# A change to a kernel

A Trainium2 kernel in Tile. Each change is traced through the code before it is run; then its result is given, and at the end why.

## The inputs

From the reference program:

~~~python
D_MODEL = 1024
BATCH = 1
SEQ = 1024
DEPTH = 2
GRID_W = 64
CTX_LEN = 256
N_GROUPS = 4
GROUP_HEADS = 4
GROUP_WIDTH = D_MODEL // N_GROUPS
HEAD_DIM = GROUP_WIDTH // GROUP_HEADS
D_MIX = N_GROUPS * GROUP_WIDTH
A_KV_HEADS = 2
B_KV_HEADS = 2
Q_BLOCK = 128
WINDOW = 128
WIN_BLOCK = 128
MLSTM_CHUNK = 64
NA_KH = 8
NA_KW = 16
D_FF = ((8 * D_MODEL // 3 + 127) // 128) * 128
CONV_W = 3
ROPE_THETA = 10000.0
EPS = 1e-6
NEG_INF = -1e30
SPLIT_SIZES = (GROUP_WIDTH, A_KV_HEADS * HEAD_DIM, A_KV_HEADS * HEAD_DIM,
               GROUP_WIDTH, B_KV_HEADS * HEAD_DIM, B_KV_HEADS * HEAD_DIM,
               GROUP_WIDTH, GROUP_WIDTH, GROUP_WIDTH, GROUP_WIDTH, 4 * GROUP_HEADS,
               GROUP_WIDTH, GROUP_WIDTH, GROUP_WIDTH)
D_IN = sum(SPLIT_SIZES)
kernel_name = 'hybrid_parallel_heads_dit_block'
_drawn_inputs = setup_inputs
def setup_inputs(seed: int = 0) -> dict:
    key = jax.random.key(seed)
    ks = jax.random.split(key, 24)
    nrm = jax.random.normal
    f32 = jnp.float32
    gate_noise = 0.1 * nrm(ks[10], (DEPTH, 4, GROUP_HEADS), f32)
    forget_bias = jnp.linspace(3.0, 6.0, GROUP_HEADS, dtype=f32)
    gate_bias = gate_noise + jnp.array([0.0, 1.0, 0.0, 1.0], f32)[None, :, None] * forget_bias[None, None, :]
    return {
        'x': nrm(ks[0], (BATCH, SEQ, D_MODEL), f32),
        'c': nrm(ks[1], (BATCH, D_MODEL), f32),
        'ctx': nrm(ks[2], (BATCH, CTX_LEN, D_MODEL), f32),
        'c_ctx': nrm(ks[3], (D_MODEL,), f32),
        'w_mod': nrm(ks[4], (DEPTH, D_MODEL, 6 * D_MODEL), f32) * (0.5 * D_MODEL ** -0.5),
        'b_mod': 0.02 * nrm(ks[5], (DEPTH, 6 * D_MODEL), f32),
        'g_norm1': 1.0 + 0.05 * nrm(ks[6], (DEPTH, D_MODEL), f32),
        'g_norm2': 1.0 + 0.05 * nrm(ks[7], (DEPTH, D_MODEL), f32),
        'w_in': nrm(ks[8], (DEPTH, D_MODEL, D_IN), f32) * D_MODEL ** -0.5,
        'a_q_gain': 1.0 + 0.05 * nrm(ks[9], (DEPTH, HEAD_DIM), f32),
        'a_k_gain': 1.0 + 0.05 * nrm(ks[11], (DEPTH, HEAD_DIM), f32),
        'b_sink': 0.5 * nrm(ks[12], (DEPTH, GROUP_HEADS), f32),
        'c_gate_bias': gate_bias.reshape(DEPTH, 4 * GROUP_HEADS),
        'd_rel_bias': 0.2 * nrm(ks[13], (DEPTH, GROUP_HEADS, 2 * NA_KH - 1, 2 * NA_KW - 1), f32),
        'g_group': 1.0 + 0.05 * nrm(ks[14], (DEPTH, D_MIX), f32),
        'w_out': nrm(ks[15], (DEPTH, D_MIX, D_MODEL), f32) * D_MIX ** -0.5,
        'w_up': nrm(ks[16], (DEPTH, D_MODEL, 2 * D_FF), f32) * D_MODEL ** -0.5,
        'conv_w': nrm(ks[17], (DEPTH, CONV_W, 2 * D_FF), f32) * CONV_W ** -0.5,
        'conv_b': 0.02 * nrm(ks[18], (DEPTH, 2 * D_FF), f32),
        'w_down': nrm(ks[19], (DEPTH, D_FF, D_MODEL), f32) * D_FF ** -0.5,
        'g_final': 1.0 + 0.05 * nrm(ks[20], (D_MODEL,), f32),
    }
def setup_inputs(seed=0):
    import zlib
    import numpy as np
    out = dict(_drawn_inputs(seed))
    spreads = {}
    factors = {'a_q_gain': 8.0, 'a_k_gain': 8.0, 'b_sink': 8.0, 'd_rel_bias': 4.971, 'conv_b': 5.552}
    for name, (base, spread) in spreads.items():
        noise = np.random.default_rng([zlib.crc32(name.encode()), seed]).standard_normal(out[name].shape)
        drawn = base * np.exp(spread * noise) if base else spread * noise
        out[name] = __import__('jax').numpy.asarray(drawn.astype(out[name].dtype))
    for name, factor in factors.items():
        out[name] = (out[name] * factor).astype(out[name].dtype)
    return out
~~~

## The kernel

This version passes the check below. Parts that the changes do not touch are left out, as marked.

~~~python
from contextlib import ExitStack
import numpy as np
import concourse.bass as bass
import concourse.tile as tile
from concourse import mybir
F32 = mybir.dt.float32
F32R = mybir.dt.float32r
BF16 = mybir.dt.bfloat16
AF = mybir.ActivationFunctionType
ALU = mybir.AluOpType
PSUM = bass.MemoryType.PSUM
AX = mybir.AxisListType
P = 128
D = 1024
KD = 8
NCTX = 256
NLAT = 1024
NTOK = NCTX + NLAT
NT = NTOK // P
HD = 64
# ... lines 21 to 33 left out
class Net:
# ... lines 35 to 38 left out
    def sb(self, stack, name, bufs=1, side=None):
        return stack.enter_context(self.tc.tile_pool(name=name, bufs=bufs, side=side, reuse_waits="tile"))
    def ps(self, stack, name, bufs=1):
        return stack.enter_context(self.tc.tile_pool(name=name, bufs=bufs, space=PSUM, reuse_waits="tile"))
    def split(self, hi, lo, src):
        nc = self.nc
        nc.scalar.copy(out=hi, in_=src)
        nc.vector.tensor_tensor(out=lo, in0=src, in1=f32v(hi), op=ALU.subtract)
    def mm3(self, out, terms):
        nc = self.nc
        n = len(terms)
        for i, ((lh, ll), (rh, rl)) in enumerate(terms):
            nc.tensor.matmul(out, lh, rh, start=(i == 0), stop=False)
            nc.tensor.matmul(out, lh, rl, start=False, stop=False)
            nc.tensor.matmul(out, ll, rh, start=False, stop=(i == n - 1))
    def build(self):
        nc, a = self.nc, self.a
        with ExitStack() as st:
            self.const = c = self.sb(st, "const")
            self.vecp = self.sb(st, "vec", bufs=2)
            self.ident = c.tile([P, P], F32, name="ident")
            nc.sync.dma_start(self.ident, a["ident"])
            self.ii = c.tile([P, HD], F32, name="ii")
            nc.sync.dma_start(self.ii, a["ii"])
            self.ones = c.tile([P, P], F32, name="ones")
# ... lines 64 to 69 stand in the diff
                self.cond_vector(s2)
            for l in range(self.layers):
                self.layer(l)
            self.final()
    def dram(self):
        tc = self.tc
        self.sA_qk = tc.dram_tile([NT, P, 6, 2, HD], F32, name="sA_qk")
        self.sA_v = tc.dram_tile([NT, P, P], F32, name="sA_v")
        self.sB_qk = tc.dram_tile([NT, P, 6, 2, HD], F32, name="sB_qk")
        self.sB_v = tc.dram_tile([NT, P, P], F32, name="sB_v")
        self.sD_qk = tc.dram_tile([NT, P, 8, 2, HD], F32, name="sD_qk")
        self.sD_v = tc.dram_tile([NT, P, 256], F32, name="sD_v")
        self.sC = tc.dram_tile([NT, P, 1024], F32, name="sC")
        self.sYC = tc.dram_tile([NT, P, 256], F32, name="sYC")
        self.sX = tc.dram_tile([P, KD, NTOK], F32, name="sX")
    def cond_vector(self, st):
        nc, a = self.nc, self.a
# ... lines 87 to 92 left out
        nc.tensor.transpose(t, row, self.ident[:16, :16])
        th = p.tile([P, 16], F32, name="cth")
        nc.scalar.activation(out=th, in_=t, func=AF.Tanh, scale=0.5)
        h = p.tile([P, 16], F32, name="chalf")
        nc.vector.tensor_scalar(h, t, 0.5, None, ALU.mult)
        nc.vector.memset(self.stat, 0.0)
        nc.vector.scalar_tensor_tensor(
            out=self.stat[:, :, 0:2].rearrange("p k v -> p v k"),
            in0=th.rearrange("p (v k) -> p v k", v=2), scalar=1.0,
            in1=h.rearrange("p (v k) -> p v k", v=2), op0=ALU.add, op1=ALU.mult)
    def vectors(self, l, st, pp, tag):
# ... lines 104 to 116 left out
        nc.tensor.transpose(t[:, 0:112], r1, self.ident[:112, :112])
        nc.tensor.transpose(t[:, 112:208], r2, self.ident[:96, :96])
        v = vp.tile([P, 208], F32, tag="vec", name="vec")
        nc.vector.tensor_copy(v, t[:, 0:208])
        for o in (24, 68, 112, 156):
            nc.vector.tensor_scalar(v[:, o + 22:o + 44], v[:, o + 22:o + 44], 0.5, None, ALU.mult)
# ... lines 123 to 127 left out
    def mod_section(self, l, sec, pool, pp, tag, modT):
# ... lines 129 to 132 left out
        for g in range(4):
            c0 = sec * 2048 + g * 512
            nc.sync.dma_start(br[32 * g:32 * g + 2, :],
                              a["b_mod"][l:l + 1, c0:c0 + 512].broadcast_to([2, 512]))
        for k in range(KD):
            w = pool.tile([P, 2048], F32, tag="wmod", name="wmod")
            nc.sync.dma_start(w, a["w_mod"][l, k * P:(k + 1) * P, sec * 2048:(sec + 1) * 2048])
            for g in range(4):
                nc.tensor.matmul(acc[32 * g:32 * g + 32, :], self.stat[:, k, :], w[:, g * 512:(g + 1) * 512],
                                 start=(k == 0), stop=(k == KD - 1), skip_group_check=True)
# ... lines 143 to 145 left out
        nc.vector.tensor_tensor(out=row, in0=acc, in1=br, op=ALU.add)
# ... lines 147 to 153 left out
    def rstd_rows(self, xs, n, p, pp, tag, dim=float(D)):
        nc = self.nc
        nb = n // P
# ... lines 157 to 159 left out
        for i in range(nb):
# ... lines 161 to 163 left out
        ms = p.tile([P, nb], F32, tag="nms", name="nms")
        nc.vector.tensor_scalar(ms, ss[:, 0:nb], 1.0 / dim, EPS, ALU.mult, ALU.add)
        rs = p.tile([P, nb], F32, tag="nrs", name="nrs")
        nc.gpsimd.tensor_tensor(rs, ms, self.mhalf[:, 0:nb], ALU.pow)
        return rs
    def norm_mod(self, xs, n, hi, lo, scale, bias, p, pp, tag):
        nc = self.nc
        nb = n // P
        rs = self.rstd_rows(xs, n, p, pp, tag)
        bc = pp.tile([P, 512], F32, tag=tag, name="rsbc")
        dg = p.tile([P, nb, P], F32, tag="ndg", name="ndg")
# ... lines 175 to 179 left out
        for k in range(KD):
            nc.scalar.activation(out=t[:, k], in_=t[:, k], func=AF.Identity, scale=scale[:, k:k + 1],
                                 bias=bias[:, k:k + 1])
        nc.scalar.copy(out=hi, in_=t)
        nc.vector.tensor_tensor(out=lo, in0=t, in1=f32v(hi), op=ALU.subtract)
    def layer(self, l):
        nc, a, tc = self.nc, self.a, self.tc
        need_ctx = l < 1
        self.l, self.need_ctx = l, need_ctx
# ... lines 189 to 202 left out
    def load_x(self, st, pp, tag):
        nc, a = self.nc, self.a
        p = self.sb(st, "xin", bufs=2)
        for i in range(NT):
            xi = p.tile([P, D], F32, tag="xi", name="xi")
            src = a["ctx"][0, i * P:(i + 1) * P] if i < 2 else a["x"][0, (i - 2) * P:(i - 1) * P]
# ... lines 209 to 220 left out
    def phase1(self, l, st, modT):
        nc, a, tc = self.nc, self.a, self.tc
        need_ctx = self.need_ctx
        hp = self.sb(st, f"hT{l}")
        wp = self.sb(st, f"win{l}", bufs=9)
        pm = self.ps(st, f"p1m{l}", bufs=3)
        self.hT = []
        with ExitStack() as s2:
# ... lines 229 to 242 left out
            for i in range(NT):
                hi = hp.tile([P, KD, P], F32R, name=f"hh{i}")
                lo = hp.tile([P, KD, P], F32R, name=f"hl{i}")
# ... lines 246 to 264 left out
    def gains(self, l, c):
# ... lines 266 to 271 left out
        for h in range(6):
            src = a["a_q_gain"] if h < 4 else a["a_k_gain"]
# ... lines 274 to 278 left out
    def proj_chunk(self, l, chunk, wp, pm, ep):
        nc, a = self.nc, self.a
        name, c0, w = chunk
        need_ctx = self.need_ctx
        W = []
        for half in range(2):
# ... lines 285 to 287 left out
            for k in range(4):
                hi = wp.tile([P, 512], F32R, tag="whi", name="whi")
                lo = wp.tile([P, 512], F32R, tag="wlo", name="wlo")
                self.split(hi[:, 0:w], lo[:, 0:w], raw[:, k, 0:w])
                W.append((hi, lo))
        for i in range(NT):
# ... lines 294 to 297 left out
            hi, lo = self.hT[i]
# ... lines 299 to 317 left out
    def out_a(self, i, ps, ep, full):
        nc = self.nc
        h0 = 0 if full else 4
        n = 6 - h0
        src = ps[:, h0 * HD:384].rearrange("p (h d) -> p h d", d=HD)
# ... lines 323 to 338 left out
        nc.scalar.copy(out=v, in_=ps[:, 384:512])
        nc.sync.dma_start(self.sA_v[i], v)
    def out_b(self, i, ps, ep, full):
        nc = self.nc
        h0 = 0 if full else 4
# ... lines 344 to 353 left out
        nc.scalar.copy(out=v, in_=ps[:, 384:512])
# ... lines 355 to 361 left out
        e = ep.tile([P, 512], F32, tag="st", name="e5")[:, 0:320].rearrange("p (h d) -> p h d", d=HD)
# ... lines 363 to 368 left out
        e = ep.tile([P, 512], F32, tag="st", name="e7")
        nc.scalar.copy(out=e[:, 0:192], in_=ps[:, 0:192])
# ... lines 371 to 376 left out
        e = ep.tile([P, 512], F32, tag="st", name="ec")
# ... lines 378 to 384 left out
        e = ep.tile([P, 512], F32, tag="st", name="ec")
# ... lines 386 to 390 left out
    def mlstm(self, l, st):
        nc, a = self.nc, self.a
        need_ctx = self.need_ctx
        cp, pp = self.cpool, self.cps
        R = 42
        rows = ((0, 10), (32, 42))
# ... lines 397 to 402 left out
        mask = cp.tile([P, 2, P], F32, tag="cmask0", name="cmask0")
        nc.sync.dma_start(mask, a["cmask"])
        maskb = cp.tile([P, 2, P], BF16, tag="cmask", name="cmask")
# ... lines 406 to 411 left out
        with ExitStack() as s2:
            rp = self.sb(s2, f"crow{l}", side="right")
            X = rp.tile([R, 8, P], F32, name="X")
# ... lines 415 to 449 left out
            ident = self.ident
            en = rp.tile([4, 4, 10], F32, name="en")
            for d, (r0, r1) in enumerate(rows):
                tp = pp.tile([P, 512], F32, tag=f"c{2 + d}", name="tp")
# ... lines 454 to 515 left out
    def mlstm_chunk(self, d, s, n, want, wk, pp, scal, decb, MM, selr, maskb, idb, C, hf):
# ... lines 517 to 525 left out
        if want:
            tp = pp.tile([P, 512], F32, tag="c2", name="tp")
            for j in range(4):
                nc.tensor.transpose(tp[:, j * P:(j + 1) * P], x[:, j * P:(j + 1) * P], self.ident)
            qk = wk.tile([P, 4, P], F32, tag="qk", name="qk")
            nc.scalar.copy(out=qk, in_=tp.rearrange("p (a b) -> p a b", a=4))
            st_ = [pp.tile([P, 512], F32, tag=f"c{3 - e}", name="st") for e in range(2)]
# ... lines 533 to 537 left out
            nc.tensor.matmul(dm, selr[:, r:r + 1].broadcast_to([106, P]), MM, start=True, stop=False)
            nc.tensor.matmul(dm, idb, maskb[:, d].unsqueeze(1).broadcast_to([P, 4, P]), start=False, stop=True)
            Dm = wk.tile([P, 4, P], F32, tag="Dm", name="Dm")
            for h in range(4):
                nc.scalar.activation(out=Dm[:, h], in_=dm[:, h * P:(h + 1) * P], func=AF.Exp,
                                     bias=scal[:, 0, h, r:r + 1])
            for e in range(2):
                De = Dm[:, e:4:2]
                nc.vector.tensor_tensor(out=De, in0=st_[e][:, 0:256].rearrange("p (a b) -> p a b", a=2), in1=De, op=ALU.mult)
# ... lines 547 to 551 left out
            if s > 0:
# ... lines 553 to 555 left out
                nc.vector.tensor_tensor(out=nd, in0=ni[:, 0:260].rearrange("p (h d) -> p h d", d=65),
                                        in1=scal[:, 1, :, r].unsqueeze(2).broadcast_to([P, 4, 65]), op=ALU.mult)
                nc.vector.tensor_tensor(out=nd, in0=nd, in1=pv4, op=ALU.add)
# ... lines 559 to 561 left out
            nc.vector.scalar_tensor_tensor(out=dd, in0=nd[:, :, 64], scalar=-1.0, in1=nd[:, :, 64],
                                           op0=ALU.mult, op1=ALU.max)
            nc.vector.tensor_tensor(out=dd, in0=dd, in1=scal[:, 2, :, r], op=ALU.max)
            nc.vector.reciprocal(dd, dd)
            ddb = dd.unsqueeze(2).broadcast_to([P, 4, HD])
            if d == 0:
                nc.vector.tensor_tensor(out=hf[:, n], in0=nd[:, :, 0:64], in1=ddb, op=ALU.mult)
            else:
# ... lines 570 to 572 left out
                nc.vector.tensor_tensor(out=y, in0=nd[:, :, 0:64], in1=ddb, op=ALU.mult)
                nc.gpsimd.tensor_tensor(y, y, hf[:, n], ALU.add)
                nc.gpsimd.tensor_scalar(th, th, 0.5, 0.5, ALU.mult, ALU.add)
                yf = y.rearrange("p h d -> p (h d)")
                nc.gpsimd.tensor_tensor(yf, yf, th, ALU.mult)
# ... lines 578 to 580 left out
        if s < NT - 1:
            kw = wk.tile([P, 4, HD], F32, tag="kw", name="kw")
            nc.vector.tensor_tensor(out=kw, in0=k, in1=scal[:, 3, :, r].unsqueeze(2).broadcast_to([P, 4, HD]), op=ALU.mult)
# ... lines 584 to 587 left out
            for h in range(4):
# ... lines 589 to 591 left out
                nc.vector.scalar_tensor_tensor(out=cs, in0=cs, scalar=decb[b:b + 64, h, r:r + 1],
                                               in1=dc[b:b + 64, o:o + 65], op0=ALU.mult, op1=ALU.add)
    def group_norm(self, y, yn, p):
# ... lines 595 to 597 left out
        nc.scalar.activation(out=sq, in_=y, func=AF.Square, accum_out=ss[:, 0:1])
        nc.vector.tensor_scalar(ss[:, 0:1], ss[:, 0:1], 1.0 / 256, EPS, ALU.mult, ALU.add)
        nc.gpsimd.tensor_tensor(ss[:, 1:2], ss[:, 0:1], self.mhalf[:, 0:1], ALU.pow)
        nc.vector.tensor_scalar(yn, y, ss[:, 1:2], None, ALU.mult)
    def phase2(self, l, modT):
        nc, a, tc = self.nc, self.a, self.tc
        self.yst = ExitStack()
        yp = self.sb(self.yst, f"y{l}")
        self.y = {}
        for i in range(NT):
            if i >= 2 or self.need_ctx:
                self.y[i] = yp.tile([P, D], F32, name=f"y{i}")
                nc.sync.dma_start(self.y[i][:, 512:768], self.sYC[i])
        self.side = iter(())
        self.attn_a(l)
        with ExitStack() as st:
            if l == 0:
                mp = self.sb(st, "wmod", bufs=2)
                mps = self.ps(st, "wmodp")
                self.modT_next = self.vecp.tile([P, 48, 2], F32, tag="modT", name="modT")
                self.side = (x for lm, sec, t in ((0, 1, modT), (0, 2, modT), (1, 0, self.modT_next),
                                                  (1, 1, self.modT_next), (1, 2, self.modT_next))
                             for x in self.mod_section(lm, sec, mp, mps, "mod", t))
            self.attn_b(l)
# ... lines 622 to 628 stand in the diff
        VS = [kp.tile([P, NT, P], F32R, name=f"vs{j}") for j in range(nkv)]
        with ExitStack() as s2:
            lp = self.sb(s2, name + "ld")
            for i0 in range(0, NT, 5):
                vt = lp.tile([P, 5, nkv, HD], F32, tag="vt", name="vt")
                nc.sync.dma_start(vt.rearrange("p n h d -> p n (h d)"), v_d[i0:i0 + 5].rearrange("n p c -> p n c"))
                for j in range(nkv):
                    self.split(VS[j][:, i0:i0 + 5, 0:64], VS[j][:, i0:i0 + 5, 64:128], vt[:, :, j])
            for i0 in range(0, NT, 4):
                n = min(4, NT - i0)
                kt = lp.tile([P, 4, nkv, P], F32, tag="kt", name="kt")
                for i in range(n):
# ... lines 641 to 869 stand in the diff
        corner = bp.tile([P, 2, HD], F32, name="corner", bufs=1)
        flip = bp.tile([P, P], F32, name="flip", bufs=1)
        nc.sync.dma_start(cmask, a["dcol"])
        nc.sync.dma_start(corner, a["dcorner"])
        nc.sync.dma_start(flip, a["flip"])
        rp = a["rpb_pad"]
        for h in range(4):
            pre = bp.tile([P, 14, HD], F32, tag="pre", name="pre")
            for rr in range(2):
# ... lines 879 to 962 stand in the diff
        self.xp = self.sb(self.xst, f"xT{l}", side="right")
        self.xT = self.xp.tile([P, KD, NTOK], F32, tag="xT", name="xT")
        nc.sync.dma_start(self.xT, self.sX)
        with ExitStack() as st:
            wp = self.sb(st, f"wo{l}")
            rp = self.sb(st, f"wor{l}", bufs=2)
            tp = self.sb(st, f"yT{l}", bufs=2)
            pm = self.ps(st, f"p3m{l}", bufs=4)
            W = []
            for k in range(KD):
                raw = rp.tile([P, D], F32, tag="raw", name="raw")
                nc.sync.dma_start(raw, a["w_out"][l, k * P:(k + 1) * P, :])
                hi = wp.tile([P, D], F32R, name=f"woh{k}")
                lo = wp.tile([P, D], F32R, name=f"wol{k}")
                self.split(hi, lo, raw)
                W.append((hi, lo))
            spans = [(2, 6), (6, 10)] + ([(0, 2)] if self.need_ctx else [])
            for i0, i1 in spans:
                n = (i1 - i0) * P
                v = 1 if i0 == 0 else 0
                yh = tp.tile([P, KD, 512], F32R, tag="yh", name="yh")
                yl = tp.tile([P, KD, 512], F32R, tag="yl", name="yl", bufs=1)
                for k in range(KD):
                    t = pm.tile([P, 512], F32, tag="yt", name="yt", bufs=2)
                    for i in range(i0, i1):
                        nc.tensor.transpose(t[:, (i - i0) * P:(i - i0 + 1) * P], self.y[i][:, k * P:(k + 1) * P], self.ident)
                    nc.scalar.activation(out=yh[:, k, 0:n], in_=t[:, 0:n], func=AF.Copy, scale=self.gg[:, k:k + 1])
                    nc.vector.scalar_tensor_tensor(out=yl[:, k, 0:n], in0=t[:, 0:n], scalar=self.gg[:, k:k + 1],
                                                   in1=f32v(yh[:, k, 0:n]), op0=ALU.mult, op1=ALU.subtract)
                for f in range(KD):
# ... lines 993 to 996 left out
                    nc.vector.scalar_tensor_tensor(out=xs, in0=o[:, 0:n], scalar=modT[:, 16 + f, v:v + 1], in1=xs,
                                                   op0=ALU.mult, op1=ALU.add)
# ... lines 999 to 1001 left out
    def mlp(self, l, modT, t0, T, v):
        nc, a = self.nc, self.a
        CH = min(512, T)
        nch = T // CH
        with ExitStack() as st:
# ... lines 1007 to 1009 left out
            with ExitStack() as s2:
                nrm = self.sb(s2, f"n2{l}{v}")
                sc2 = self.vecp.tile([P, KD, 2], F32, tag="sc2", name="sc2")
                nc.vector.scalar_tensor_tensor(out=sc2, in0=modT[:, 32:40, :], scalar=1.0,
                                               in1=self.g2.unsqueeze(2).broadcast_to([P, KD, 2]), op0=ALU.add, op1=ALU.mult)
# ... lines 1015 to 1025 left out
            def weight(src):
                raw = wp.tile([P, D], F32, tag="raw", name="raw", bufs=3)
                return raw, src
            def split_w(dram_ap, shape3):
# ... lines 1030 to 1032 left out
                hi = wp.tile([P, D], F32R, tag="hi", name="hi")
                lo = wp.tile([P, D], F32R, tag="lo", name="lo")
                self.split(hi, lo, raw)
                return hi, lo
            def up_tile(j):
                hi, lo = split_w(a["w_up"][l, :, j * P:(j + 1) * P].rearrange("(k p) f -> p k f", p=P), True)
                u = pu.tile([P, T], F32, tag="u", name="u", bufs=3)
                for c in range(nch):
                    self.mm3(u[:, c * CH:(c + 1) * CH],
                             [((hi[:, k * P:(k + 1) * P], lo[:, k * P:(k + 1) * P]), (H[c][0][:, k], H[c][1][:, k]))
                              for k in range(KD)])
                return u
            def conv(j, u, tag):
                o = up.tile([P, T], F32, tag=tag, name=tag)
                nc.scalar.activation(out=o, in_=u, func=AF.Identity, scale=self.cw[1][:, j:j + 1], bias=self.cb[:, j:j + 1])
                nc.vector.scalar_tensor_tensor(out=o[:, 1:T], in0=u[:, 0:T - 1], scalar=self.cw[0][:, j:j + 1],
                                               in1=o[:, 1:T], op0=ALU.mult, op1=ALU.add)
                nc.vector.scalar_tensor_tensor(out=o[:, 0:T - 1], in0=u[:, 1:T], scalar=self.cw[2][:, j:j + 1],
                                               in1=o[:, 0:T - 1], op0=ALU.mult, op1=ALU.add)
                return o
            for j0 in range(0, NF, 2):
                G, WD = [], []
                for j in (j0, j0 + 1):
                    cg = conv(j, up_tile(j), "cg")
                    th = up.tile([P, T], F32, tag="th", name="th")
                    nc.scalar.activation(out=th, in_=cg, func=AF.Tanh, scale=0.5)
                    nc.vector.scalar_tensor_tensor(out=cg, in0=th, scalar=1.0, in1=cg, op0=ALU.add, op1=ALU.mult)
                    cv = conv(NF + j, up_tile(NF + j), "cv")
                    nc.vector.tensor_tensor(out=cv, in0=cg, in1=cv, op=ALU.mult)
                    gh = gp.tile([P, T], F32R, tag="gh", name="gh")
                    gl = gp.tile([P, T], F32R, tag="gl", name="gl")
                    self.split(gh, gl, cv)
                    G.append((gh, gl))
                for j in (j0, j0 + 1):
                    WD.append(split_w(a["w_down"][l, j * P:(j + 1) * P, :], False))
# ... lines 1068 to 1151 left out
def kernel(**inputs):
# ... lines 1153 to 1156 left out
    aps = {n[3:-5]: nc.dram_tensor(n, v.shape, mybir.dt.from_np(v.dtype), kind="ExternalInput").ap()
           for n, v in arrays.items()}
    aps["out"] = nc.dram_tensor("out_0_dram", (1, NLAT, D), F32, kind="ExternalOutput").ap()
# ... lines 1160 to 1163 left out
~~~

## The check

Each version is built for the chip and then run in the instruction-level simulator with its race detector on. The run must end, and the outputs must be finite and agree with the reference within bounds. A version can fail by a data race, a semaphore race, a deadlock, NaN or inf, wrong values, a read of memory that it has not written, or a refusal by the build. The simulator fills memory that was never written with NaN and refuses most reads of bytes that still belong to an earlier tile. Tile gives a tile its slot at its first write; tiles of one tag take their slots in the order in which the code first writes them, while other ready work may be reordered; a deadlock over slots is found when the kernel is built.

## Change 1, to the kernel above

~~~diff
--- before.py
+++ after.py
@@ -64,6 +64,8 @@
             nc.vector.memset(self.ones, 1.0)
             self.mhalf = c.tile([P, 8], F32, name="mhalf")
             nc.vector.memset(self.mhalf, -0.5)
+            self.zero = c.tile([P, 512], F32, name="zero")
+            nc.vector.memset(self.zero, 0.0)
             self.dram()
             self.stat = c.tile([P, KD, 32], F32, name="stat")
             with ExitStack() as s2:
@@ -622,7 +624,7 @@
             self.attn_d(l)
             for _ in self.side:
                 pass
-    def load_kv(self, st, name, qk_d, v_d, nh, nkv, h0, pt):
+    def load_kv(self, st, name, qk_d, v_d, nh, nkv, h0):
         nc = self.nc
         kp = self.sb(st, name + "kv")
         KS = [kp.tile([P, NTOK], F32R, name=f"ks{j}") for j in range(nkv)]
@@ -641,229 +643,185 @@
                     nc.sync.dma_start(kt[:, i].rearrange("p h d -> p (h d)"),
                                       qk_d[i0 + i, :, h0:h0 + nkv].rearrange("p h u d -> p (h u d)"))
                 for j in range(nkv):
-                    t = pt.tile([P, 512], F32, tag="T", name="kT")
+                    t = self.asp.tile([P, 4, P], F32, tag="T", name="kT", bufs=self.t_bufs).rearrange("p a b -> p (a b)")
                     for i in range(n):
                         nc.tensor.transpose(t[:, i * P:(i + 1) * P], kt[:, i, j], self.ident)
                     o = KS[j][:, i0 * P:(i0 + n) * P]
                     nc.scalar.copy(out=o, in_=t[:, 0:n * P])
                     nc.vector.tensor_tensor(out=o[64:128], in0=t[64:128, 0:n * P], in1=f32v(o[64:128]), op=ALU.subtract)
         return KS, VS
-    def load_q(self, i, qk_d, qp, pt):
-        nc = self.nc
+    def load_q(self, i, qk_d):
+        nc = self.nc
+        qp = self.qp
         qt = qp.tile([P, 4, P], F32, tag="qt", name="qt")
         nc.sync.dma_start(qt.rearrange("p h d -> p (h d)"), qk_d[i, :, 0:4].rearrange("p h u d -> p (h u d)"))
-        t = pt.tile([P, 512], F32, tag="T", name="qT")
+        t = self.asp.tile([P, 4, P], F32, tag="T", name="qT", bufs=self.t_bufs).rearrange("p a b -> p (a b)")
         for h in range(4):
             nc.tensor.transpose(t[:, h * P:(h + 1) * P], qt[:, h], self.ident)
         QH = qp.tile([P, 4, P], F32R, tag="QH", name="QH")
         QL = qp.tile([P, 4, P], F32R, tag="QL", name="QL")
         self.split(QH, QL, t.rearrange("p (h t) -> p h t", h=4))
         return QH, QL
-    def scores(self, S, QH, QL, h, segs):
-        nc = self.nc
-        for o, K, k0, n in segs:
-            nc.tensor.matmul(S[:, o:o + n], QH[:, h], K[:, k0:k0 + n], start=True, stop=False)
-            nc.tensor.matmul(S[:, o:o + n], QL[:, h], K[:, k0:k0 + n], start=False, stop=True)
-    def transp(self, Pm, PTh, PTl, slot, blocks, pt):
-        nc = self.nc
-        i = 0
-        while i < len(blocks):
-            g = [blocks[i]]
-            while len(g) < 4 and i + len(g) < len(blocks):
-                nb = blocks[i + len(g)]
-                if nb[1] != g[0][1] or nb[2] != g[-1][2] + 1:
-                    break
-                g.append(nb)
-            rows, b0, n = g[0][1], g[0][2], len(g)
-            t = pt.tile([P, 512], F32, tag="T", name="pT")
-            for j, (c, r, b) in enumerate(g):
-                nc.tensor.transpose(t[:r, j * P:(j + 1) * P], Pm[:, c:c + r], self.ident)
-            src = t[:rows, 0:n * P].rearrange("p (j t) -> p j t", j=n)
-            self.split(PTh[:rows, b0:b0 + n, slot], PTl[:rows, b0:b0 + n, slot], src)
-            i += n
-    def finish_y(self, i, grp, Y, den, wp):
-        nc = self.nc
+    def run_jobs(self, jobs):
+        jobs[0]["one"]()
+        for j in range(len(jobs)):
+            if j + 1 < len(jobs):
+                jobs[j + 1]["one"]()
+            jobs[j]["two"]()
+            next(self.side, None)
+    def softmax_rows(self, chunks, q, init, den, width):
+        nc = self.nc
+        QH, QL, h = q
+        Pm = self.ap_.tile([P, width], F32, tag="Pm", name="Pm", bufs=4)
+        nm = self.ap_.tile([P, 4], F32, tag="nm", name="nm", bufs=4)
+        o = 0
+        for c, (K, bias) in enumerate(chunks):
+            n = K.shape[1]
+            S = self.asp.tile([P, 512], F32, tag="S", name="S", bufs=3)
+            nc.tensor.matmul(S[:, 0:n], QH[:, h], K, start=True, stop=False)
+            nc.tensor.matmul(S[:, 0:n], QL[:, h], K, start=False, stop=True)
+            nc.vector.tensor_tensor_reduce(out=Pm[:, o:o + n], in0=S[:, 0:n], in1=self.zero[:, 0:n] if bias is None else bias,
+                                           scale=-1.0, scalar=init, op0=ALU.add, op1=ALU.min, accum_out=nm[:, c:c + 1])
+            init = nm[:, c:c + 1]
+            o += n
+        nc.scalar.activation(out=Pm[:, 0:o], in_=Pm[:, 0:o], func=AF.Exp, scale=-1.0, bias=init, accum_out=den)
+        return Pm, init
+    def weigh(self, rows, groups, V):
+        nc = self.nc
+        O = self.asp.tile([P, 256], F32, tag="O", name="O", bufs=1)
+        ops = []
+        for g in groups:
+            hi = self.ap_.tile([P, 4, 2, P], F32R, tag="PTh", name="PTh", bufs=self.pt_bufs)
+            lo = self.ap_.tile([P, 4, 2, P], F32R, tag="PTl", name="PTl", bufs=self.pt_bufs)
+            for s, (Pm, col) in enumerate(rows):
+                mine = [j for j, b in enumerate(g) if b in col]
+                if not mine:
+                    continue
+                j0, j1 = mine[0], mine[-1] + 1
+                t = self.asp.tile([P, 4, P], F32, tag="T", name="pT", bufs=self.t_bufs)
+                for j in mine:
+                    nc.tensor.transpose(t[:, j], Pm[:, col[g[j]]:col[g[j]] + P], self.ident)
+                self.split(hi[:, j0:j1, s], lo[:, j0:j1, s], t[:, j0:j1])
+            for j, b in enumerate(g):
+                has = [b in col for _, col in rows]
+                s0, s1 = (0 if has[0] else 1), (2 if has[1] else 1)
+                for m in (hi, lo):
+                    ops.append((s0, s1, V[b], m[:, j, s0:s1].rearrange("p s t -> p (s t)")))
+        assert ops[0][0:2] == (0, 2)
+        for n, (s0, s1, v, m) in enumerate(ops):
+            nc.tensor.matmul(O[:, s0 * P:s1 * P], v, m, start=(n == 0), stop=(n == len(ops) - 1), skip_group_check=True)
+        return O
+    def finish_y(self, i, grp, Os, den, wp):
+        nc = self.nc
+        Y = self.asp.tile([P, 4, P], F32, tag="T", name="Y", bufs=self.t_bufs).rearrange("p a b -> p (a b)")[:, 0:256]
+        for h in range(4):
+            nc.tensor.matmul(Y[:, h * HD:(h + 1) * HD], Os[h], self.ii, start=True, stop=True)
         rd = wp.tile([P, 4], F32, tag="rd", name="rd")
         nc.vector.reciprocal(rd, den)
         yu = wp.tile([P, 256], F32, tag="yu", name="yu")
         nc.vector.tensor_tensor(out=yu.rearrange("p (h d) -> p h d", d=HD), in0=Y.rearrange("p (h d) -> p h d", d=HD),
                                 in1=rd.unsqueeze(2).broadcast_to([P, 4, HD]), op=ALU.mult)
         self.group_norm(yu, self.y[i][:, grp * 256:(grp + 1) * 256], wp)
-    def run_heads(self, jobs):
-        n = len(jobs)
-        for j in range(min(2, n)):
-            jobs[j][0]()
-        for j in range(n):
-            jobs[j][1]()
-            if j + 2 < n:
-                jobs[j + 2][0]()
-            if j:
-                jobs[j - 1][3]()
-            jobs[j][2]()
-            next(self.side, None)
-        jobs[n - 1][3]()
+    def attn_pools(self, st, name, pt_bufs):
+        self.qp = self.sb(st, name + "q", bufs=2)
+        self.wp = self.sb(st, name + "w", bufs=2)
+        self.ap_ = self.sb(st, name + "p")
+        self.asp = self.ps(st, name + "s")
+        self.pt_bufs = pt_bufs
+        self.t_bufs = 3 if self.need_ctx and name[0] in "bd" else 4
     def attn_a(self, l):
-        nc = self.nc
         with ExitStack() as st:
-            qp = self.sb(st, f"aq{l}", bufs=2)
-            wp = self.sb(st, f"aw{l}", bufs=2)
-            tp = self.sb(st, f"at{l}", bufs=2)
-            pt = self.ps(st, f"apt{l}", bufs=2)
-            po = self.ps(st, f"apo{l}", bufs=1)
-            sp = self.ps(st, f"aps{l}", bufs=1)
-            KS, VS = self.load_kv(st, f"a{l}", self.sA_qk, self.sA_v, 6, 2, 4, pt)
-            S = sp.tile([P, 2560], F32, name="S")
+            self.attn_pools(st, f"a{l}", 3)
+            KS, VS = self.load_kv(st, f"a{l}", self.sA_qk, self.sA_v, 6, 2, 4)
             jobs = []
             for i in range(0 if self.need_ctx else 2, NT):
                 t = {}
-                for h in range(4):
-                    jobs.append(self.job_a(i, h, t, S, KS, VS, qp, wp, tp, pt, po))
-            self.run_heads(jobs)
-    def job_a(self, i, h, t, S, KS, VS, qp, wp, tp, pt, po):
-        nc = self.nc
-        kv, hh = h // 2, h % 2
-        nk = NCTX if i < 2 else NTOK
-        cuts, base = ((512, 512, 256), 0) if hh == 0 else ((256, 512, 512), 1280)
-        Sh = S[:, base:base + nk]
-        def scores():
-            if h == 0:
-                t["q"] = self.load_q(i, self.sA_qk, qp, pt)
-                t["den"] = wp.tile([P, 4], F32, tag="den", name="den")
-            segs, o = [], 0
-            for n in cuts:
-                n = min(n, nk - o)
-                if n > 0:
-                    segs.append((base + o, KS[kv], o, n))
-                    o += n
-            self.scores(S, *t["q"], h, segs)
-            nm = t["nm", h] = wp.tile([P, 1], F32, tag="nm", name="nm", bufs=4)
-            nc.vector.tensor_reduce(out=nm, in_=Sh, axis=AX.X, op=ALU.max, negate=True)
-        def exps():
-            Pm = t["P", h] = wp.tile([P, NTOK], F32, tag="Pm", name="Pm", bufs=3)
-            nc.scalar.activation(out=Pm[:, 0:nk], in_=Sh, func=AF.Exp, bias=t["nm", h], accum_out=t["den"][:, h:h + 1])
-        def trans():
-            if hh == 0:
-                t["hi"] = tp.tile([P, NT, 2, P], F32R, tag="PTh", name="PTh")
-                t["lo"] = tp.tile([P, NT, 2, P], F32R, tag="PTl", name="PTl")
-            self.transp(t["P", h], t["hi"], t["lo"], hh, [(b * P, P, b) for b in range(nk // P)], pt)
-        def rest(hi=None):
-            if hh:
-                self.pv_pair(kv, [VS[kv][:, b] for b in range(nk // P)], t, po, pt, wp)
-                if kv:
-                    self.finish_y(i, 0, t["Y"], t["den"], wp)
-        return scores, exps, trans, rest
-    def pv_pair(self, kv, Vb, t, po, pt, wp):
-        nc = self.nc
-        O = po.tile([P, 256], F32, tag="O", name="O")
-        n = len(Vb)
-        for b in range(n):
-            for j, m in enumerate((t["hi"], t["lo"])):
-                nc.tensor.matmul(O, Vb[b], m[:, b].rearrange("p s t -> p (s t)"),
-                                 start=(b == 0 and j == 0), stop=(b == n - 1 and j == 1))
-        Os = wp.tile([P, 256], F32, tag="Os", name="Os")
-        nc.scalar.copy(out=Os, in_=O)
-        Yt = pt.tile([P, 512], F32, tag="T", name="Y")
-        for s in range(2):
-            nc.tensor.matmul(Yt[:, s * 64:s * 64 + 64], Os[:, s * P:(s + 1) * P], self.ii, start=True, stop=True)
-        if kv == 0:
-            t["Y"] = wp.tile([P, 256], F32, tag="Yacc", name="Yacc")
-        nc.vector.tensor_copy(t["Y"][:, kv * 128:kv * 128 + 128], Yt[:, 0:128])
+                for kv in range(2):
+                    jobs.append(self.job_ab(0, i, kv, t, KS, VS, self.sA_qk, None, None))
+            self.run_jobs(jobs)
     def attn_b(self, l):
         nc, a = self.nc, self.a
         with ExitStack() as st:
             cp = self.sb(st, f"bc{l}")
-            qp = self.sb(st, f"bq{l}", bufs=2)
-            wp = self.sb(st, f"bw{l}", bufs=2)
-            tp = self.sb(st, f"bt{l}", bufs=2)
-            pt = self.ps(st, f"bpt{l}", bufs=2)
-            po = self.ps(st, f"bpo{l}", bufs=1)
-            sp = self.ps(st, f"bps{l}", bufs=2)
+            self.attn_pools(st, f"b{l}", 3)
             mask = cp.tile([P, 384], F32, name="bmask")
             nc.sync.dma_start(mask, a["bmask"])
             sink = cp.tile([P, 4], F32, name="sink")
             nc.sync.dma_start(sink, a["b_sink"][l:l + 1, :].broadcast_to([P, 4]))
-            KS, VS = self.load_kv(st, f"b{l}", self.sB_qk, self.sB_v, 6, 2, 4, pt)
+            nsink = cp.tile([P, 4], F32, name="nsink")
+            nc.vector.tensor_scalar(nsink, sink, -1.0, None, ALU.mult)
+            KS, VS = self.load_kv(st, f"b{l}", self.sB_qk, self.sB_v, 6, 2, 4)
             jobs = []
             for i in range(0 if self.need_ctx else 2, NT):
                 t = {}
-                for h in range(4):
-                    jobs.append(self.job_b(i, h, t, KS, VS, mask, sink, qp, wp, tp, pt, po, sp))
-            self.run_heads(jobs)
-    def job_b(self, i, h, t, KS, VS, mask, sink, qp, wp, tp, pt, po, sp):
-        nc = self.nc
-        kv, hh = h // 2, h % 2
-        k0, k1 = (0, 0) if i < 2 else (max(i - 1, 2), min(i + 1, NT - 1) + 1)
-        nloc = (k1 - k0) * P
-        m0 = (k0 - (i - 1)) * P
-        w0 = 512 - nloc
-        blocks = list(range(k0, k1)) + [0, 1]
-        def scores():
-            if h == 0:
-                t["q"] = self.load_q(i, self.sB_qk, qp, pt)
-                for n in ("den", "mx", "nm", "es"):
-                    t[n] = wp.tile([P, 4], F32, tag=n, name=n)
-            S = t["S", h] = sp.tile([P, 1024], F32, tag="S", name="S")
-            segs = [(w0, KS[kv], k0 * P, nloc)] if nloc else []
-            segs.append((512, KS[kv], 0, NCTX))
-            self.scores(S, *t["q"], h, segs)
-            if nloc:
-                nc.vector.tensor_tensor(out=S[:, w0:512], in0=S[:, w0:512], in1=mask[:, m0:m0 + nloc], op=ALU.add)
-            hs = slice(h, h + 1)
-            nc.vector.tensor_reduce(out=t["mx"][:, hs], in_=S[:, w0:768], axis=AX.X, op=ALU.max)
-            nc.vector.tensor_scalar(t["nm"][:, hs], t["mx"][:, hs], sink[:, hs], -1.0, ALU.max, ALU.mult)
-        def exps():
-            hs = slice(h, h + 1)
-            nc.scalar.activation(out=t["es"][:, hs], in_=sink[:, hs], func=AF.Exp, bias=t["nm"][:, hs])
-            Pm = t["P", h] = wp.tile([P, 640], F32, tag="Pm", name="Pm", bufs=3)
-            nc.scalar.activation(out=Pm[:, 0:nloc + NCTX], in_=t["S", h][:, w0:768], func=AF.Exp, bias=t["nm"][:, hs],
-                                 accum_out=t["den"][:, hs])
-        def trans():
-            if hh == 0:
-                t["hi"] = tp.tile([P, 5, 2, P], F32R, tag="PTh", name="PTh")
-                t["lo"] = tp.tile([P, 5, 2, P], F32R, tag="PTl", name="PTl")
-            self.transp(t["P", h], t["hi"], t["lo"], hh, [(b * P, P, b) for b in range(len(blocks))], pt)
-        def rest():
-            if hh:
-                self.pv_pair(kv, [VS[kv][:, b] for b in blocks], t, po, pt, wp)
-                if kv:
-                    nc.vector.tensor_tensor(out=t["den"], in0=t["den"], in1=t["es"], op=ALU.add)
-                    self.finish_y(i, 1, t["Y"], t["den"], wp)
-        return scores, exps, trans, rest
+                for kv in range(2):
+                    jobs.append(self.job_ab(1, i, kv, t, KS, VS, self.sB_qk, mask, (sink, nsink)))
+            self.run_jobs(jobs)
+    def job_ab(self, grp, i, kv, t, KS, VS, qk_d, mask, sink):
+        nc = self.nc
+        K = KS[kv]
+        if i < 2:
+            loc = []
+        elif grp == 0:
+            loc = list(range(2, NT))
+        else:
+            loc = list(range(max(i - 1, 2), min(i + 1, NT - 1) + 1))
+        chunks = [(K[:, 0:NCTX], None)]
+        if loc and grp == 0:
+            chunks = [(K[:, o:min(o + 512, NTOK)], None) for o in range(0, NTOK, 512)]
+        elif loc:
+            m0 = (loc[0] - (i - 1)) * P
+            n = len(loc) * P
+            chunks.append((K[:, loc[0] * P:loc[0] * P + n], mask[:, m0:m0 + n]))
+        blocks = [0, 1] + loc
+        col = {b: j * P for j, b in enumerate(blocks)}
+        width = NTOK if grp == 0 else 640
+        if grp == 0:
+            groups = [blocks[j:j + 4] for j in range(0, len(blocks), 4)]
+        else:
+            groups = [blocks[0:3], blocks[3:]] if len(blocks) > 4 else [blocks]
+        def one():
+            if kv == 0:
+                t["q"] = self.load_q(i, qk_d)
+                t["den"] = self.wp.tile([P, 4], F32, tag="den", name="den", bufs=3)
+                if sink:
+                    t["es"] = self.wp.tile([P, 4], F32, tag="es", name="es", bufs=3)
+            t["rows", kv] = []
+            for hh in range(2):
+                h = 2 * kv + hh
+                init = 3.0e38 if sink is None else sink[1][:, h:h + 1]
+                Pm, nm = self.softmax_rows(chunks, (*t["q"], h), init, t["den"][:, h:h + 1], width)
+                if sink:
+                    nc.scalar.activation(out=t["es"][:, h:h + 1], in_=sink[0][:, h:h + 1], func=AF.Exp, bias=nm)
+                t["rows", kv].append((Pm, col))
+        def two():
+            O = self.weigh(t["rows", kv], groups, {b: VS[kv][:, b] for b in blocks})
+            if kv == 0:
+                t["Os"] = self.wp.tile([P, 4, P], F32, tag="Os", name="Os")
+            nc.scalar.copy(out=t["Os"][:, 2 * kv:2 * kv + 2], in_=O.rearrange("p (s t) -> p s t", s=2))
+            if kv:
+                den = t["den"]
+                if sink:
+                    nc.vector.tensor_tensor(out=den, in0=den, in1=t["es"], op=ALU.add)
+                self.finish_y(i, grp, [t["Os"][:, h] for h in range(4)], den, self.wp)
+        return dict(one=one, two=two)
     def attn_d(self, l):
-        nc, a = self.nc, self.a
         with ExitStack() as st:
             cp = self.sb(st, f"dc{l}")
-            qp = self.sb(st, f"dq{l}", bufs=2)
-            wp = self.sb(st, f"dw{l}", bufs=2)
-            tp = self.sb(st, f"dt{l}", bufs=2)
-            pt = self.ps(st, f"dpt{l}", bufs=2)
-            po = self.ps(st, f"dpo{l}", bufs=1)
-            sp = self.ps(st, f"dps{l}", bufs=2)
+            self.attn_pools(st, f"d{l}", 3)
             EP = [cp.tile([P, 14, HD], F32, name=f"ep{h}") for h in range(4)]
             EI = [cp.tile([P, 9, HD], F32, name=f"ei{h}") for h in range(4)]
             with ExitStack() as s2:
-                self.bias_d(l, s2, EP, EI, sp)
-            KS, VS = self.load_kv(st, f"d{l}", self.sD_qk, self.sD_v, 8, 4, 4, pt)
+                self.bias_d(l, s2, EP, EI)
+            KS, VS = self.load_kv(st, f"d{l}", self.sD_qk, self.sD_v, 8, 4, 4)
             pairs = ([(0, 1)] if self.need_ctx else []) + [(i, i + 1) for i in range(2, NT, 2)]
             jobs = []
             for pair in pairs:
                 t = {}
-                info = []
-                for i in pair:
-                    qi = i - 2
-                    if i < 2:
-                        info.append((0, 0, None))
-                    elif 2 <= qi <= 5:
-                        info.append((2 * qi - 4, 9, 0))
-                    else:
-                        r0 = 0 if qi < 2 else 8
-                        info.append((r0, 8, r0 - 2 * qi + 6))
-                ub = sorted({b for r0, nr, _ in info for b in range(2 + r0 // 2, 2 + (r0 + nr + 1) // 2)})
                 for h in range(4):
-                    for s in range(2):
-                        jobs.append(self.job_d(pair, h, s, t, info, [0, 1] + ub, KS, VS, EP, EI, qp, wp, tp, pt, po, sp))
-            self.run_heads(jobs)
-    def bias_d(self, l, st, EP, EI, sp):
+                    jobs.append(self.job_d(pair, h, t, KS, VS, EP, EI))
+            self.run_jobs(jobs)
+    def bias_d(self, l, st, EP, EI):
         nc, a = self.nc, self.a
         bp = self.sb(st, f"db{l}", bufs=2)
         cmask = bp.tile([P, HD], F32, name="cmask", bufs=1)
@@ -879,84 +837,65 @@
                 src = rp[l, h, 1 - rr:15 - rr, 0:HD]
                 src = bass.AP(tensor=src.tensor, offset=src.offset, ap=[[1, HD]] + [list(x) for x in src.ap])
                 nc.sync.dma_start(pre[64 * rr:64 * rr + 64], src)
-            S = sp.tile([P, 1024], F32, tag="S", name="S")
-            pf = pre.rearrange("p a b -> p (a b)")
-            nc.tensor.matmul(S[:, 0:512], flip, pf[:, 0:512], start=True, stop=True)
-            nc.tensor.matmul(S[:, 512:896], flip, pf[:, 512:896], start=True, stop=True)
-            nc.vector.tensor_tensor(out=EP[h], in0=S[:, 0:896].rearrange("p (a b) -> p a b", b=HD),
-                                    in1=cmask.unsqueeze(1).broadcast_to([P, 14, HD]), op=ALU.add)
+            for b in range(2):
+                S = self.asp.tile([P, 512], F32, tag="S", name="S", bufs=3)
+                nc.tensor.matmul(S[:, 0:448], flip, pre[:, 7 * b:7 * b + 7].rearrange("p a b -> p (a b)"), start=True, stop=True)
+                nc.vector.tensor_tensor(out=EP[h][:, 7 * b:7 * b + 7], in0=S[:, 0:448].rearrange("p (a b) -> p a b", b=HD),
+                                        in1=cmask.unsqueeze(1).broadcast_to([P, 7, HD]), op=ALU.add)
             nc.gpsimd.tensor_copy(EI[h], EP[h][:, 2:11])
             for b, s in ((0, 0), (1, 8)):
                 nc.gpsimd.tensor_tensor(EI[h][:, s], EI[h][:, s], corner[:, b], ALU.add)
-    def job_d(self, pair, h, s, t, info, blocks, KS, VS, EP, EI, qp, wp, tp, pt, po, sp):
-        nc = self.nc
-        i = pair[s]
-        r0, nr, j0 = info[s]
-        nloc = nr * HD
-        w0 = 768 - nloc
-        def scores():
+    def job_d(self, pair, h, t, KS, VS, EP, EI):
+        nc = self.nc
+        K = KS[h]
+        info = []
+        for i in pair:
+            qi = i - 2
+            if i < 2:
+                info.append((0, 0, None))
+            elif 2 <= qi <= 5:
+                info.append((2 * qi - 4, 9, EI[h]))
+            else:
+                r0 = 0 if qi < 2 else 8
+                j0 = r0 - 2 * qi + 6
+                info.append((r0, 8, EP[h][:, j0:j0 + 8]))
+        cols = []
+        for r0, nr, _ in info:
+            c = {0: 0, 1: P}
+            c.update({2 + r0 // 2 + j: NCTX + j * P for j in range((nr + 1) // 2)})
+            cols.append(c)
+        both = sorted((set(cols[0]) & set(cols[1])) - {0, 1})
+        first, second = sorted(set(cols[0]) - set(cols[1])), sorted(set(cols[1]) - set(cols[0]))
+        blocks = [0, 1] + both[:2] + first + both[2:] + second
+        groups = [blocks[j:j + 4] for j in range(0, len(blocks), 4)]
+        def one():
             if h == 0:
-                t["q", s] = self.load_q(i, self.sD_qk, qp, pt)
-                t["den", s] = wp.tile([P, 4], F32, tag=f"den{s}", name="den")
-                t["Y", s] = wp.tile([P, 256], F32, tag=f"Yacc{s}", name="Yacc")
-            S = t["S", h, s] = sp.tile([P, 1024], F32, tag="S", name="S")
-            segs = []
-            if nr:
-                k0 = NCTX + r0 * HD
-                n1 = 512 - w0
-                segs = [(w0, KS[h], k0, n1), (512, KS[h], k0 + n1, 256)]
-            segs.append((768, KS[h], 0, NCTX))
-            self.scores(S, *t["q", s], h, segs)
-            if nr:
-                bias = (EI[h] if nr == 9 else EP[h][:, j0:j0 + 8]).rearrange("p a b -> p (a b)")
-                nc.vector.tensor_tensor(out=S[:, w0:768], in0=S[:, w0:768], in1=bias, op=ALU.add)
-            nm = t["nm", h, s] = wp.tile([P, 1], F32, tag="nm", name="nm", bufs=4)
-            nc.vector.tensor_reduce(out=nm, in_=S[:, w0:1024], axis=AX.X, op=ALU.max, negate=True)
-        def exps():
-            Pm = t["P", h, s] = wp.tile([P, 832], F32, tag="Pm", name="Pm", bufs=3)
-            nc.scalar.activation(out=Pm[:, 0:nloc + NCTX], in_=t["S", h, s][:, w0:1024], func=AF.Exp,
-                                 bias=t["nm", h, s], accum_out=t["den", s][:, h:h + 1])
-        spans = []
-        for r0_, nr_, _ in info:
-            spans.append({2 + r0_ // 2 + c: min(2, nr_ - 2 * c) * HD for c in range((nr_ + 1) // 2)})
-        def trans():
-            if s == 0:
-                t["hi", h] = tp.tile([P, 8, 2, P], F32R, tag="PTh", name="PTh")
-                t["lo", h] = tp.tile([P, 8, 2, P], F32R, tag="PTl", name="PTl")
-            bl = [(c * P, r, blocks.index(b)) for c, (b, r) in enumerate(sorted(spans[s].items()))]
-            args = (t["P", h, s], t["hi", h], t["lo", h], s)
-            self.transp(*args, [(nloc, P, 0), (nloc + P, P, 1)], pt)
-            self.transp(*args, [x for x in bl if x[1] == P], pt)
-            self.transp(*args, [x for x in bl if x[1] < P], pt)
-        def rest():
-            if s == 0:
-                return
-            O = po.tile([P, 256], F32, tag="O", name="O")
-            ops = [(0, 0, 2, P), (1, 0, 2, P)]
-            for bi, b in enumerate(blocks):
-                if bi >= 2:
-                    u = [(x, spans[x][b]) for x in range(2) if b in spans[x]]
-                    if len(u) == 2 and u[0][1] == u[1][1]:
-                        ops.append((bi, 0, 2, u[0][1]))
-                    else:
-                        ops += [(bi, x, x + 1, r) for x, r in u]
-            n = 0
-            for bi, s0, s1, r in ops:
-                for m in (t["hi", h], t["lo", h]):
-                    nc.tensor.matmul(O[:, s0 * P:s1 * P], VS[h][:r, blocks[bi]],
-                                     m[:r, bi, s0:s1].rearrange("p s t -> p (s t)"),
-                                     start=(n == 0), stop=(n == 2 * len(ops) - 1), skip_group_check=True)
-                    n += 1
-            Os = wp.tile([P, 256], F32, tag="Os", name="Os")
-            nc.scalar.copy(out=Os, in_=O)
-            Yt = pt.tile([P, 512], F32, tag="T", name="Yt")
-            for x in range(2):
-                nc.tensor.matmul(Yt[:, x * 64:x * 64 + 64], Os[:, x * P:(x + 1) * P], self.ii, start=True, stop=True)
-            for x in range(2):
-                nc.vector.tensor_copy(t["Y", x][:, h * 64:h * 64 + 64], Yt[:, x * 64:x * 64 + 64])
-                if h == 3:
-                    self.finish_y(pair[x], 3, t["Y", x], t["den", x], wp)
-        return scores, exps, trans, rest
+                for s in range(2):
+                    t["q", s] = self.load_q(pair[s], self.sD_qk)
+                    t["den", s] = self.wp.tile([P, 4], F32, tag=f"den{s}", name="den")
+            t["rows", h] = []
+            for s in range(2):
+                r0, nr, bias = info[s]
+                chunks = [(K[:, 0:NCTX], None)]
+                if nr:
+                    n = nr * HD // 2
+                    bf = bias.rearrange("p a b -> p (a b)")
+                    for c in range(2):
+                        k0 = NCTX + r0 * HD + c * n
+                        chunks.append((K[:, k0:k0 + n], bf[:, c * n:(c + 1) * n]))
+                Pm, _ = self.softmax_rows(chunks, (*t["q", s], h), 3.0e38, t["den", s][:, h:h + 1], 896)
+                if nr == 9:
+                    nc.gpsimd.memset(Pm[:, 832:896], 0.0)
+                t["rows", h].append((Pm, cols[s]))
+        def two():
+            O = self.weigh(t["rows", h], groups, {b: VS[h][:, b] for b in blocks})
+            if h == 0:
+                t["Os"] = self.wp.tile([P, 4, 2, P], F32, tag="Os", name="Os")
+            nc.scalar.copy(out=t["Os"][:, h], in_=O.rearrange("p (s t) -> p s t", s=2))
+            if h == 3:
+                for s in range(2):
+                    self.finish_y(pair[s], 3, [t["Os"][:, x, s] for x in range(4)], t["den", s], self.wp)
+        return dict(one=one, two=two)
     def phase3(self, l, modT):
         nc, a = self.nc, self.a
         self.xst = ExitStack()
~~~

### Trace

1. Hunks in order.
- `build`: adds `self.zero`, [128,512] fp32, in the `const` pool, set by VectorE.
- `load_kv`, `load_q`: the transposes go to tag "T" of `self.asp` with `t_bufs` slots.
- `scores`, `transp`, `run_heads`, `pv_pair` are removed. `run_jobs`, `softmax_rows` (tags S×3, Pm×4, nm×4) and `weigh` (O×1, PTh/PTl×3, T) are added. `finish_y` now forms Y in a T tile.
- `attn_pools` sets `t_bufs` to 3 or 4. `attn_a` and `attn_b` use `job_ab`, two heads a job; `nsink` is new.
- `bias_d`: two 448-column S tiles per head. `job_d`: one head and two query tiles a job, plus a GpSimd memset of `Pm[:, 832:896]`.

2. PSUM banks. S [128,512], T [128,4,128] and O (padded) take one bank each. Phase a uses 3+4+1 = 8, and the old phase a used 2+1+5 = 8. Phases b and d at layer 0 use 3+3+1 = 7, equal to the old 2+1+2×2 = 7 beside `wmodp`. At layer 1 `wmodp` is not opened, so 3+4+1 = 8 fits.

3. SBUF, per partition.
- Phase a: Pm grows from 3×5120 to 4×5120 B; PT falls from 40 KiB to 24 KiB. Net smaller.
- Phase d: Pm grows from 9984 to 14336 B, PT falls from 32 to 24 KiB, Os plus Yacc goes from 6 to 8 KiB. Net about 1.75 KiB smaller, against 2 KiB for `zero`.
- Phase b grows by about 6.5 KiB, but holds 20 KiB of KS/VS where d holds 40 KiB.
- `zero` adds 2 KiB to every other phase; those totals rest on lines left out and cannot be formed.

4. Can the slot order cycle? `run_jobs` writes one(0), one(1), two(0), one(2), two(1), and so on. Each one() takes two Pm slots. one(0) and one(1) fill four, and one(2) follows two(0), whose transposes are the last readers of job 0's rows. one(j+1) always follows two(j−1), so four suffice. `nm` is last read by the Exp instructions of its own one(). Each S and T tile is read out directly after its writes.

5. PTh/PTl are all written before the O matmuls of `weigh`; while the group count does not pass `pt_bufs` = 3, none of these writes waits on a matmul written after it. Phase a has 10 blocks, giving groups of 4, 4, 2: exactly three. Phase b has at most two, phase d at most two (8 blocks). The next job's tiles wait on matmuls written earlier. No wait points forward.

6. QH/QL in d have two slots and a pair takes both. The next pair's `load_q` stands in its one() with h = 0, after one() with h = 3 of the previous pair, the last score matmuls to read them. `den0`/`den1` have two slots: pair p+1 takes the second while pair p's `finish_y` is pending, and pair p−1 is finished. `Os` (two slots) and O (one slot, freed by the ScalarE copy) are taken in two() only, in code order.

7. The softmax arithmetic. Read by its argument names, `tensor_tensor_reduce` writes −(S+bias) to Pm and folds the minimum, seeded by `scalar=init`, into `nm[:, c]`; the Trainium skill does not say how this instruction orders scale and seed. At most three chunks use columns 0 to 2 of four. The last column holds −max, and `Exp` with `scale=-1.0, bias=init` gives exp(S+bias−max). In b the seed is `nsink`, so nm = −max(rowmax, sink), and `es` = exp(sink+nm) matches the removed code. Only `in0` lies in PSUM, within the one-PSUM-input limit of the Trainium skill's page "PSUM — Partial Sum Buffer". `zero` and `nsink` are written in full before any job.

8. Indices in `job_ab`.
- Group 0, i ≥ 2: chunks of 512, 512, 256 keys; `blocks` = 0..9 and `col[b]` = 128·b, which matches the key order.
- i < 2: one chunk of 256, blocks [0,1].
- Group 1, i = 2: loc [2,3], m0 = 128, n = 256.
- i = 5: loc [4,5,6], m0 = 0, n = 384, o = 640 = width, groups [0,1,4] and [5,6].
- i = 9: loc [8,9], m0 = 0, n = 256.
Context sits at columns 0 to 255 and the local blocks follow, as `col` states. Head 2kv+s lands in `Os[:, 2kv+s]` and in `Y[:, h*64:...]`, which agrees with `den[:, h]`.

9. Indices in `job_d`.
- Pair (2,3): r0 = 0, nr = 8, j0 = 6 and 4, both rows on blocks 2..5, o = 768.
- Pair (4,5): r0 = 0 and 2, nr = 9, blocks 2..6 and 3..7. The list is [0,1,3,4,2,5,6,7]; in the second group `mine` is [0,1,2] for row 0 and [1,2,3] for row 1, both contiguous, so `split` reads only transposed parts of `t`.
- Pair (6,7): r0 = 4 and 6, blocks up to 9.
- Pair (8,9): r0 = 8, j0 = 2 and 0, keys up to 256+512+512 = 1280.
Single-row blocks read `m[:, j, 0:1]` or `m[:, j, 1:2]`, the half that was written.

10. Is the half block read unwritten? With nr = 9 two chunks of 288 give o = 832, and the fifth local block is transposed from `Pm[:, 768:896]`. `nc.gpsimd.memset(Pm[:, 832:896], 0.0)` writes the tail in SBUF, which GpSimd may reach, before `weigh`; Tile orders the transpose behind it. Exp and `den` cover only `0:o`, so the zeros stay zeros and the 64 extra V rows add nothing.

11. Accumulation in O. Only n = 0 has `start`, and the assert holds since block 0 is in both rows: it writes all 256 columns. Later 128-column matmuls add onto set bits. In `finish_y` four matmuls share one bank, each with `start=True, stop=True` on its own 64 columns. The same skill page states that such a start clears bits and leaves the data, so VectorE reads all four results.

12. `bias_d` flips rows 0 to 6 and 7 to 13 separately; 7×64 = 448 columns lie in one bank and fill all of `EP[h]`. `next(self.side, None)` runs fewer times, and `for _ in self.side` drains the rest before phase 3. The removed blocks carried no hand-written waits; ScalarE and VectorE reads of one T tile are serialised by Tile per bank.

13. Weighing. No printed line leads to a slot cycle, a bank overflow, an unwritten read or a wrong index. The riskiest new access is the transpose of `Pm[:, 768:896]`, closed by the memset of `Pm[:, 832:896]`. What stays open is the builder's handling of `tensor_tensor_reduce` with add/min and a pointer seed, and the 2 KiB of `zero` in phases whose totals are left out; either would show as a refusal or wrong values. The version is expected to pass.

Verdict before the run: it passes the check (chance of passing: 66 in 100).

### Result

The version passed the check.

## Why change 1 passed

A near version read memory that it had not written, or went out of bounds:

~~~text
RuntimeError: Attempt to read data for psum tensor pT_8927 (id: 802) accessed memory that's potentially conflicting with
  - pT_8817 (line 701, 
~~~

From that version to this one:

~~~diff
--- before.py
+++ after.py
@@ -865,6 +865,7 @@
             c.update({2 + r0 // 2 + j: NCTX + j * P for j in range((nr + 1) // 2)})
             cols.append(c)
-        local = sorted((set(cols[0]) | set(cols[1])) - {0, 1})
-        blocks = [0, 1] + local
+        both = sorted((set(cols[0]) & set(cols[1])) - {0, 1})
+        first, second = sorted(set(cols[0]) - set(cols[1])), sorted(set(cols[1]) - set(cols[0]))
+        blocks = [0, 1] + both[:2] + first + both[2:] + second
         groups = [blocks[j:j + 4] for j in range(0, len(blocks), 4)]
         def one():
~~~

The weak place is in `weigh`: it transposes only the blocks in `mine`, but `self.split(hi[:, j0:j1, s], lo[:, j0:j1, s], t[:, j0:j1])` reads the whole span. Each row's blocks must therefore be contiguous within a group. That rule comes from the code; the refusal of stale bytes comes from the message.

Phases a and b give both rows one `col`, so `mine` is always full. In `job_d`, pair (4,5) has blocks 2..6 and 3..7. `blocks = [0, 1] + both[:2] + first + both[2:] + second` gives groups [0,1,3,4] and [2,5,6,7]: the first is full for both rows, the second has `mine` [0,1,2] and [1,2,3]. Pair (6,7) behaves alike.

The near version's sorted union gives a first group [0,1,2,3]. Row 1 lacks block 2, so `mine` is [0,1,3] and `split` reads `t[:, 0:4]`, with `t[:, 2]` never transposed. Those bytes still belong to an earlier tile of tag "T", which fits the message: pT_8927 reading what pT_8817 held. Pair (4,5) is likely the first case; the message does not name it.

No matmul reads that stale part, since block 2 uses `m[:, j, 0:1]` only, so the near version's values might be right on a chip (not run). The pass is a simulator result only.

The trace in hindsight. Step 9 decided it: it built [0,1,3,4,2,5,6,7] and found `mine` contiguous for both rows. Step 13 ranked the `Pm[:, 768:896]` transpose as riskiest and did not name the block order, which is what the near run failed on.

Step 7 read `tensor_tensor_reduce` from its argument names. Step 2 did not need the size of `wmodp`, since its seven banks at layer 0 equal the old count; step 3 left open phase totals that rest on left-out lines. The pass settles these doubts for the build and the simulator: the add/min form with a pointer seed is accepted and agrees with the reference, and the banks and the 2 KiB of `zero` fit.

To carry over. Where a loop fills only selected parts of a tile and one later instruction reads from the first selected index to the last, list the selection for every group and row and check that it has no gap, above all where two rows with different block sets share one grouping.
